# A change to a kernel

A Trainium2 kernel in Tile for eight cores. Each change is traced through the code before it is run; then its result is given, and at the end why.

## The inputs

From the reference program:

~~~python
D_MODEL = 1024
BATCH = 1
SEQ = 2048
DEPTH = 1
N_MIXERS = 2
D_RNN = 1280
LRU_BLOCKS = 16
LRU_BLOCK_W = D_RNN // LRU_BLOCKS
CONV_W = 4
LRU_C = 8.0
N_HEADS = 16
N_KV_HEADS = 4
HEAD_DIM = 64
GROUP = N_HEADS // N_KV_HEADS
WINDOW = 128
ATT_BLOCK = WINDOW
Q_DIM = N_HEADS * HEAD_DIM
KV_DIM = N_KV_HEADS * HEAD_DIM
QKV_DIM = Q_DIM + 2 * KV_DIM
N_GROUPS = 4
EXPERTS_PER_GROUP = 8
N_EXPERTS = N_GROUPS * EXPERTS_PER_GROUP
TOP_K = 2
D_EXPERT = 512
MOE_BLOCK = 128
ALPHA = (2 * DEPTH) ** 0.25
BETA = (8 * DEPTH) ** -0.25
LN_EPS = 1e-5
N_REC_LAYERS = (DEPTH + N_MIXERS - 1) // N_MIXERS
N_ATT_LAYERS = DEPTH // N_MIXERS
kernel_name = 'hybrid_rglru_swa_sink_alibi_hmoe'
~~~

The reference program's inputs, by name, type and shape, before any split over the cores:

~~~text
x: bfloat16 [1, 2048, 1024]
rec_w_in: bfloat16 [1, 1024, 2560]
rec_conv_w: bfloat16 [1, 4, 1280]
rec_conv_b: bfloat16 [1, 1280]
rec_w_r: bfloat16 [1, 16, 80, 80]
rec_b_r: bfloat16 [1, 1280]
rec_w_i: bfloat16 [1, 16, 80, 80]
rec_b_i: bfloat16 [1, 1280]
rec_lambda: bfloat16 [1, 1280]
rec_w_out: bfloat16 [1, 1280, 1024]
att_w_qkv: bfloat16 [0, 1024, 1536]
att_sinks: bfloat16 [0, 16]
att_w_o: bfloat16 [0, 1024, 1024]
moe_w_group: bfloat16 [1, 1024, 4]
moe_b_group: bfloat16 [1, 4]
moe_w_expert: bfloat16 [1, 1024, 32]
moe_b_expert: bfloat16 [1, 32]
moe_w1: bfloat16 [1, 32, 1024, 512]
moe_w3: bfloat16 [1, 32, 1024, 512]
moe_w2: bfloat16 [1, 32, 512, 1024]
ln_g: bfloat16 [1, 2, 1024]
ln_b: bfloat16 [1, 2, 1024]
~~~

## The kernel

This version passes the check below.

~~~python
import concourse.bass as bass
from concourse import mybir
from concourse.masks import make_identity
from concourse.libnrt import PhysicalAddress, get_dma_mask_from_physical, logical_to_physical_core_id
ACT = mybir.ActivationFunctionType
ALU = mybir.AluOpType
AX = mybir.AxisListType
BF = mybir.dt.bfloat16
F32 = mybir.dt.float32
U32 = mybir.dt.uint32
I32 = mybir.dt.int32
RG = [list(range(8))]
ALPHA = 2.0 ** 0.25
AHI = 1.1875
EPS = 1e-5
NM = 10
NK = 8
T = 256
CAP = 224
CORES = ("core_a", "core_b", "hbm")
def input_shard_spec():
    return {}
def kernel(tc, ins, outs):
    nc = tc.nc
    out = outs[0]
    pid = nc.partition_id()
    v, s, g, te = nc.vector, nc.scalar, nc.gpsimd, nc.tensor
    import contextlib
    with contextlib.ExitStack() as ctx:
        E = ctx.enter_context
        dp = E(tc.tile_pool(name="dram", bufs=1, space=bass.MemoryType.DRAM))
        pp = E(tc.tile_pool(name="psum", bufs=8, space=bass.MemoryType.PSUM))
        cp = E(tc.sbuf_pool(name="const", bufs=1))
        wk = E(tc.sbuf_pool(name="work", bufs=2))
        bp = E(tc.sbuf_pool(name="big", bufs=1))
        def B(name, shape, dt, kb, bufs=1):
            return bp.tile(shape, dt, name=name, offset=int(kb * 1024), bufs=bufs)
        def ps(shape, dt=F32):
            return pp.tile(shape, dt, tag="ps", name="ps")
        def after(a, b):
            tc.add_manual_dep(a.ins, b.ins.name, mybir.DependencyInfo(mybir.DependencyClass.Sync, mybir.DependencyReason.DATA), reason="issue order")
        xg = [dp.tile([1024, 1024], BF, name=f"xg{t}") for t in range(2)]
        send = [dp.tile([512, 1024], BF, name=f"send{t}") for t in range(2)]
        x_own = cp.tile([128, 2, 1024], BF, name="x_own")
        x1 = cp.tile([128, 2, 1024], BF, name="x1")
        idn = cp.tile([128, 128], BF, name="idn")
        tri = cp.tile([128, 128], BF, name="tri")
        trm = cp.tile([128, 128], BF, name="trm")
        ones = cp.tile([128, 128], BF, name="ones")
        wr = cp.tile([128, NK, 36], BF, name="wr")
        brow = cp.tile([1, 36], BF, name="brow")
        prm = cp.tile([128, 80], F32, name="prm")
        p1 = tc.sbuf_pool(name="p1", bufs=1)
        P1 = p1.__enter__()
        winx = B("winx", [128, NK, 1280], BF, 0)
        wing = B("wing", [128, NK, 1280], BF, 20)
        w1 = [B(f"w1_{e}", [128, NK, 512], BF, 40 + 8 * e) for e in range(4)]
        wout = B("wout", [128, NM, 1024], BF, 72)
        bd = B("bd", [128, 2, NM, 384], BF, 92)
        wri = B("wri", [80, 2, 16, 80], BF, 117)
        dg = B("dg", [128, 4, NM, 128], BF, 107)
        xh = B("xh", [3, 1024], BF, 141)
        praw = P1.tile([96, 128], BF, name="praw")
        warm = cp.tile([128, 512], BF, name="warm")
        v.memset(warm[:], 0.0)
        make_identity(nc, idn[:])
        wps = ps([128, 512])
        for i in range(9):
            te.matmul(wps[:], warm[:, 0:128], warm[:], start=True, stop=True)
        xs = ins["x"]
        for t in range(2):
            nc.sync.dma_start(out=x_own[:, t], in_=xs[0, bass.ds(pid * T + t * 128, 128), :])
        hoff = (pid * T + 2045) % 2048
        nc.scalar.dma_start(out=praw[0:40, :], in_=ins["rec_conv_w"][0].rearrange("k (m p) -> (k m) p", p=128))
        nc.scalar.dma_start(out=praw[40:50, :], in_=ins["rec_conv_b"][0].rearrange("(m p) -> m p", p=128))
        nc.scalar.dma_start(out=praw[50:60, :], in_=ins["rec_lambda"][0].rearrange("(m p) -> m p", p=128))
        nc.scalar.dma_start(out=xh[:], in_=xs[0, bass.ds(hoff, 3), :])
        wsrc = ins["rec_w_in"][0].rearrange("(k p) c -> p k c", p=128)
        nc.sync.dma_start(out=winx[:, :, 0:256], in_=wsrc[:, :, 1280:1536])
        nc.sync.dma_start(out=wri[:, 0], in_=ins["rec_w_r"][0].rearrange("n k j -> k n j"))
        nc.sync.dma_start(out=wri[:, 1], in_=ins["rec_w_i"][0].rearrange("n k j -> k n j"))
        nc.sync.dma_start(out=winx[:, :, 256:640], in_=wsrc[:, :, 1536:1920])
        for i, nm in enumerate(["rec_b_r", "rec_b_i"]):
            nc.scalar.dma_start(out=praw[60 + 10 * i:70 + 10 * i, :], in_=ins[nm][0].rearrange("(m p) -> m p", p=128))
        nc.sync.dma_start(out=winx[:, :, 640:896], in_=wsrc[:, :, 1920:2176])
        nc.sync.dma_start(out=winx[:, :, 896:1280], in_=wsrc[:, :, 2176:2560])
        nc.sync.dma_start(out=wing[:, :, 0:640], in_=wsrc[:, :, 0:640])
        nc.sync.dma_start(out=wing[:, :, 640:1280], in_=wsrc[:, :, 640:1280])
        nc.sync.dma_start(out=wout[:], in_=ins["rec_w_out"][0].rearrange("(m p) c -> p m c", p=128))
        nc.sync.dma_start(out=wr[:, :, 0:4], in_=ins["moe_w_group"][0].rearrange("(k p) c -> p k c", p=128))
        nc.sync.dma_start(out=wr[:, :, 4:36], in_=ins["moe_w_expert"][0].rearrange("(k p) c -> p k c", p=128))
        nc.sync.dma_start(out=brow[:, 0:4], in_=ins["moe_b_group"][0:1, :])
        nc.sync.dma_start(out=brow[:, 4:36], in_=ins["moe_b_expert"][0:1, :])
        w1l = lambda e: nc.sync.dma_start(out=w1[e][:], in_=ins["moe_w1"][0, bass.ds(pid * 4 + e, 1)].rearrange("o (k p) f -> p (o k) f", p=128))
        for e in range(3):
            w1l(e)
        zv = [send[a // 2][(a % 2) * 256:(a % 2) * 256 + 256, :].rearrange("(p t) d -> p (t d)", t=2) for a in range(4)]
        def zero_rows(a, dep=None):
            i = nc.sync.dma_start(out=zv[a].rearrange("p (a b) -> p a b", a=4), in_=warm[:].unsqueeze(1).to_broadcast([128, 4, 512]))
            if dep is not None:
                after(i, dep)
        zero_rows(2)
        zero_rows(3)
        ew = P1.tile([80, 336], BF, name="ew")
        g.memset(ew[:], 0.0)
        g.affine_select(out=ew[:], in_=ew[:], compare_op=ALU.not_equal, fill=1.0, base=128, pattern=[[-1, 336]], channel_multiplier=1)
        t16 = cp.tile([128, 16], F32, name="t16")
        v.memset(t16[:, 0:8], 1.0)
        v.memset(t16[:, 8:16], 0.0)
        m8 = cp.tile([128, 8], F32, name="m8")
        v.tensor_copy(m8[:], t16[:, bass.ds(8 - pid, 8)])
        hm = cp.tile([128, 1], F32, name="hm")
        v.tensor_copy(hm[:], m8[:, 0:1])
        xT = B("xT", [128, NK, T + 3], BF, 122)
        for t in range(2):
            px = ps([128, NK, 128], BF)
            for k in range(NK):
                te.transpose(px[:, k, :], x_own[:, t, k * 128:(k + 1) * 128], idn[:])
            v.tensor_copy(xT[:, :, 3 + t * 128:3 + (t + 1) * 128], px[:])
        pt = ps([128, 60], BF)
        te.transpose(pt[:], praw[0:60, :], idn[0:60, 0:60])
        v.tensor_copy(prm[:, 0:60], pt[:])
        lam = prm[:, 50:60]
        sp1 = P1.tile([128, 10], F32, name="sp1")
        sp2 = P1.tile([128, 10], F32, name="sp2")
        c1h = P1.tile([128, 10], F32, name="c1h")
        c256 = P1.tile([128, 10], F32, name="c256")
        s.activation(sp1[:], lam, ACT.Abs)
        s.activation(sp1[:], sp1[:], ACT.Exp, scale=-1.0)
        s.activation(sp1[:], sp1[:], ACT.Ln, bias=1.0)
        v.tensor_scalar(sp2[:], lam, -1.0, 0.0, ALU.mult, ALU.max)
        v.tensor_add(sp2[:], sp2[:], sp1[:])
        v.tensor_scalar(c1h[:], sp2[:], -4.0, 0.0, ALU.mult, ALU.add)
        v.tensor_scalar(c256[:], sp2[:], -4.0 * T, 0.0, ALU.mult, ALU.add)
        ph = ps([128, NK, 4], BF)
        for k in range(NK):
            te.transpose(ph[:, k, 0:3], xh[:, k * 128:(k + 1) * 128], idn[0:3, 0:3])
        v.tensor_scalar(xT[:, :, 0:3], ph[:, :, 0:3], hm[:], None, ALU.mult)
        cw = lambda k, m: prm[:, k * 10 + m:k * 10 + m + 1]
        cb = lambda m: prm[:, 40 + m:41 + m]
        for lo in range(0, NM, 2):
            g.memset(bd[:, :, lo:lo + 2, :], 0.0)
        xr = B("xr", [128, NM, T + 3], BF, 126.5)
        xc = B("xc", [128, NM, T], BF, 132)
        aa = B("aa", [128, NM, T], F32, 137)
        uu = B("uu", [128, NM, T], F32, 147)
        gx = B("gx", [128, NM, T], BF, 157)
        gt = B("gt", [128, NM, T], BF, 162)
        hh = B("hh", [128, NM, T], BF, 167)
        sr = P1.tile([128, NM], F32, name="sr")
        carry = P1.tile([128, 2, NM], F32, name="carry")
        hbr = P1.tile([128, 20], F32, name="hbr")
        def params():
            pt2 = ps([128, 80], BF)
            te.transpose(pt2[:], praw[0:80, :], idn[0:80, 0:80])
            v.tensor_scalar(hbr[:], pt2[:, 60:80], 0.5, 0.0, ALU.mult, ALU.add)
        def mk_dg(m):
            for k in range(4):
                if k % 2 and m > 1:
                    s.activation(dg[:, k, m, :], idn[:], ACT.Copy, scale=cw(k, m))
                else:
                    v.tensor_scalar(dg[:, k, m, :], idn[:], cw(k, m), None, ALU.mult)
        def mk_bd(mi):
            n0 = (128 * mi) // 80
            n1 = (128 * mi + 127) // 80
            nb = n1 - n0 + 1
            pb = ps([128, 2, nb * 80])
            for n in range(n0, n1 + 1):
                off = 128 - (80 * n - 128 * mi)
                te.matmul(pb[:, :, (n - n0) * 80:(n - n0 + 1) * 80], ew[:, off:off + 128], wri[:, :, n, :], start=True, stop=True)
            c0 = 80 * n0 - 128 * (mi - 1)
            (s.copy if mi % 2 else v.tensor_copy)(bd[:, :, mi, c0:c0 + 80 * nb], pb[:])
        def do_xr(m):
            pr = ps([128, T + 3])
            for k in range(NK):
                te.matmul(pr[:], winx[:, k, m * 128:(m + 1) * 128], xT[:, k, :], start=(k == 0), stop=(k == NK - 1))
            v.tensor_copy(xr[:, m, :], pr[:])
        def do_conv(m):
            pc = ps([128, T])
            for k in range(4):
                te.matmul(pc[:], dg[:, k, m, :], xr[:, m, k:k + T], start=(k == 0), stop=(k == 3))
            v.tensor_scalar(xc[:, m, :], pc[:], cb(m), None, ALU.add)
        def do_gates(m):
            g5 = (m // 5) * 5
            mis = [mi for mi in (m - 1, m, m + 1) if g5 <= mi < g5 + 5]
            pg = ps([128, 2, T])
            for w in range(2):
                for j, mi in enumerate(mis):
                    c0 = 128 * (m - mi + 1)
                    te.matmul(pg[:, w, :], bd[:, w, mi, c0:c0 + 128], xc[:, mi, :], start=(j == 0), stop=(j == len(mis) - 1))
            tr = P1.tile([128, T], F32, name="tr", bufs=2)
            ti = P1.tile([128, T], BF, name="ti", bufs=2)
            s.activation(tr[:], pg[:, 0, :], ACT.Tanh, bias=hbr[:, m:m + 1], scale=0.5, accum_out=sr[:, m:m + 1])
            s.activation(ti[:], pg[:, 1, :], ACT.Tanh, bias=hbr[:, 10 + m:11 + m], scale=0.5)
            s.activation(aa[:, m, :], tr[:], ACT.Exp, bias=c1h[:, m:m + 1], scale=c1h[:, m:m + 1])
            g.tensor_tensor(uu[:, m, :], aa[:, m, :], aa[:, m, :], ALU.mult)
            v.scalar_tensor_tensor(gx[:, m, :], ti[:], 1.0, xc[:, m, :], ALU.add, ALU.mult)
        carried = []
        def do_scan(m):
            (g if m < 5 or m in (6, 8) else v).tensor_tensor(uu[:, m, :], uu[:, m, :], gx[:, m, :], ALU.mult)
            hs = P1.tile([128, T], F32, name="hs", bufs=2)
            v.tensor_tensor_scan(hs[:], aa[:, m, :], uu[:, m, :], 0.0, ALU.mult, ALU.add)
            last = (v if m == 9 else g).tensor_copy(carry[:, 1, m:m + 1], hs[:, T - 1:T])
            carried.append(last)
        sqb = P1.tile([128, 1], F32, name="sqb")
        v.memset(sqb[:], 0.25 * (1.0 + 2.0 ** -22))
        def do_sqrt(lo, hi):
            s.activation(uu[:, lo:hi, :], uu[:, lo:hi, :], ACT.Sqrt, scale=-0.25, bias=sqb[:])
            for m in range(lo, hi):
                do_scan(m)
        man = tc.manual_schedule(engines={mybir.EngineType.PE, mybir.EngineType.Activation})
        man.__enter__()
        mk_dg(0)
        mk_dg(1)
        for m in range(NM + 3):
            if m in (2, 4):
                for mi in range(5):
                    mk_bd(mi + (5 if m == 4 else 0))
            if m < NM:
                do_xr(m)
            if m + 2 < NM:
                mk_dg(m + 2)
            if m == 1:
                params()
            if 0 <= m - 1 < NM:
                do_conv(m - 1)
            if 0 <= m - 3 < NM:
                do_gates(m - 3)
            if m - 3 == 4:
                do_sqrt(0, 5)
        at = P1.tile([128, NM], F32, name="at")
        v.tensor_mul(at[:], sr[:], c1h[:])
        v.tensor_add(at[:], at[:], c256[:])
        s.activation(carry[:, 0, :], at[:], ACT.Exp)
        do_sqrt(5, 8)
        do_sqrt(8, 10)
        call = B("call", [128, 8, 2 * NM], F32, 117)
        with tc.collective(replica_groups=RG, shared_outs=[call[:]], sems=1) as cc:
            inc = cc.remote_dma_broadcast_einops(call[:], carry[:].rearrange("p a m -> p (a m)"), remote_sem=cc.sems[0], repeat="R p f -> S p R f")
            cc.wait_inc(cc.sems[0], inc, acquire=[call[:]])
        for m in range(NM):
            pq = ps([128, T])
            for k in range(NK):
                te.matmul(pq[:], wing[:, k, m * 128:(m + 1) * 128], xT[:, k, :][:, 3:T + 3], start=(k == 0), stop=(k == NK - 1))
            s.activation(gt[:, m, :], pq[:], ACT.Gelu_apprx_tanh)
        man.__exit__(None, None, None)
        g.memset(ones[:], 1.0)
        g.memset(tri[:], 0.0)
        g.affine_select(out=tri[:], in_=tri[:], compare_op=ALU.is_ge, fill=1.0, base=0, pattern=[[-1, 128]], channel_multiplier=1)
        g.tensor_scalar(trm[:], tri[:], -1.0, None, ALU.add)
        it8 = cp.tile([128, 8], F32, name="it8")
        g.iota(it8[:], pattern=[[1, 8]], base=0, channel_multiplier=0, allow_small_or_imprecise_dtypes=True)
        thr8 = cp.tile([128, 8], F32, name="thr8")
        g.iota(thr8[:], pattern=[[4, 8]], base=0, channel_multiplier=0, allow_small_or_imprecise_dtypes=True)
        idA = cp.tile([128, 2, 128], BF, name="idA")
        v.tensor_scalar(idA[:, 0, :], idn[:], AHI, None, ALU.mult)
        v.tensor_scalar(idA[:, 1, :], idn[:], ALPHA - AHI, None, ALU.mult)
        vc = cp.tile([128, 4, 2, 16], BF, name="vc")
        g.iota(vc[:, :, 0, :], pattern=[[0, 4], [0, 16]], base=0, channel_multiplier=1, allow_small_or_imprecise_dtypes=True)
        g.iota(vc[:, :, 1, :].rearrange("p j (c k) -> p j c k", k=2), pattern=[[0, 4], [1, 8], [0, 2]], base=0, channel_multiplier=0, allow_small_or_imprecise_dtypes=True)
        vo = cp.tile([128, 8, 2], BF, name="vo")
        g.iota(vo[:], pattern=[[1, 8], [0, 2]], base=-8, channel_multiplier=0, allow_small_or_imprecise_dtypes=True)
        nm8 = cp.tile([128, 8], F32, name="nm8")
        v.tensor_scalar(nm8[:], m8[:], -1.0, 1.0, ALU.mult, ALU.add)
        pj = cp.tile([128, 4], F32, name="pj")
        v.tensor_scalar(pj[:], it8[:, 0:4], 0.0, None, ALU.add)
        v.scalar_tensor_tensor(pj[:], it8[:, bass.ds(pid, 1)].to_broadcast([128, 4]), 4.0, pj[:], ALU.mult, ALU.add)
        scm = cp.tile([128, 4, 8], F32, name="scm")
        g.memset(scm[:], 1.0)
        g.memset(scm[:, :, 0:1], 0.0)
        gb0 = B("gb0", [128, 2, 1024], BF, 100)
        for i, nm in enumerate(["ln_g", "ln_b"]):
            nc.sync.dma_start(out=gb0[:, i, :], in_=ins[nm][0, 0].partition_broadcast(128))
        w3 = [B(f"w3_{e}", [128, NK, 512], BF, 8 * e) for e in range(4)]
        w3src = lambda e: ins["moe_w3"][0, bass.ds(pid * 4 + e, 1)].rearrange("o (k p) f -> p (o k) f", p=128)
        ca = P1.tile([128, NM, 8], F32, name="ca")
        ch = P1.tile([128, NM, 8], F32, name="ch")
        co = P1.tile([128, NM, 8], F32, name="co")
        cv = call[:].rearrange("p r (a m) -> p a m r", a=2)
        m8b = m8[:].unsqueeze(1).to_broadcast([128, NM, 8])
        nm8b = nm8[:].unsqueeze(1).to_broadcast([128, NM, 8])
        got = v.tensor_tensor(ca[:], cv[:, 0], m8b, ALU.mult)
        after(w1l(3), carried[-1])
        for e in range(3):
            after(nc.sync.dma_start(out=w3[e][:], in_=w3src(e)), carried[-1])
        v.tensor_tensor(ca[:], ca[:], nm8b, ALU.add)
        v.memset(ca[:, :, 0:1], 0.0)
        v.tensor_tensor(ch[:], cv[:, 1], m8b, ALU.mult)
        v.tensor_tensor_scan(co[:].rearrange("p m r -> p (m r)"), ca[:].rearrange("p m r -> p (m r)"), ch[:].rearrange("p m r -> p (m r)"), 0.0, ALU.mult, ALU.add)
        def layer_norm(zs, tmp, dst, gb):
            st = wk.tile([128, 2, 6], F32, name="st")
            mv = wk.tile([128, 2], F32, name="mv")
            rs = wk.tile([128, 1], F32, name="rs")
            for h in range(2):
                v.bn_stats(st[:, h, :], zs[h][:])
            v.bn_aggr(mv[:], st[:])
            v.tensor_scalar(rs[:], mv[:, 1:2], EPS, None, ALU.add)
            s.activation(rs[:], rs[:], ACT.Sqrt)
            for h in range(2):
                hs_ = slice(h * 512, (h + 1) * 512)
                v.scalar_tensor_tensor(tmp[:, hs_], zs[h][:], mv[:, 0:1], gb[:, 0, hs_], ALU.subtract, ALU.mult)
                if h == 0:
                    v.reciprocal(rs[:], rs[:])
                end = v.scalar_tensor_tensor(dst[:, hs_], tmp[:, hs_], rs[:], gb[:, 1, hs_], ALU.mult, ALU.add)
            return end
        def residual(src):
            zs = [ps([128, 512]) for _ in range(2)]
            for h in range(2):
                for w in range(2):
                    te.matmul(zs[h][:], idA[:, w, :], src[:, h * 512:(h + 1) * 512], start=(w == 0), stop=False)
            return zs
        z1 = [B(f"z1_{t}", [128, 1024], F32, 92 + 4 * t) for t in range(2)]
        x1T = [B(f"x1T{t}", [128, NK, 128], BF, 163 + 2 * t) for t in range(2)]
        it128 = cp.tile([128, 128, 16], BF, name="it128")
        g.iota(it128[:], pattern=[[1, 128], [0, 16]], base=1, channel_multiplier=0, allow_small_or_imprecise_dtypes=True)
        inf = [cp.tile([128, 8, 2], F32, name=f"inf{t}") for t in range(2)]
        info = [cp.tile([128, 2], F32, name=f"info{t}") for t in range(2)]
        gate = cp.tile([128, 2, 2], F32, name="gate")
        P2box = []
        rts, sl, sx, mk_at, x1T_at = [[None] * 2 for _ in range(5)]
        def router(t):
            px = ps([128, NK, 128], BF)
            for k in range(NK):
                te.transpose(px[:, k, :], x1[:, t, k * 128:(k + 1) * 128], idn[:])
            s.copy(x1T[t][:, 0:4, :], px[:, 0:4, :])
            x1T_at[t] = v.tensor_copy(x1T[t][:, 4:8, :], px[:, 4:8, :])
            yield
            pl = ps([128, 36])
            te.matmul(pl[:], ones[0:1, :], brow[:], start=True, stop=False)
            for k in range(NK):
                te.matmul(pl[:], x1T[t][:, k, :], wr[:, k, :], start=False, stop=(k == NK - 1))
            lg = wk.tile([128, 8], F32, name="lg")
            gm = wk.tile([128, 8], F32, name="gm")
            gi = wk.tile([128, 8], U32, name="gi")
            gf = wk.tile([128, 1], F32, name="gf")
            pen = wk.tile([128, 4], F32, name="pen")
            le = wk.tile([128, 4, 8], F32, name="le")
            lef = le[:].rearrange("p a b -> p (a b)")
            em = wk.tile([128, 8], F32, name="em")
            ei = wk.tile([128, 8], U32, name="ei")
            g.memset(lg[:], -3.0e38)
            v.tensor_copy(lg[:, 0:4], pl[:, 0:4])
            v.max(out=gm[:], in_=lg[:])
            v.max_index(out=gi[:], in_max=gm[:], in_values=lg[:])
            v.tensor_copy(gf[:], gi[:, 0:1])
            v.tensor_scalar(pen[:], it8[:, 0:4], gf[:], -3.0e38, ALU.not_equal, ALU.mult)
            v.tensor_tensor(le[:], pl[:, 4:36].rearrange("p (a b) -> p a b", a=4), pen[:].unsqueeze(2).to_broadcast([128, 4, 8]), ALU.add)
            v.max(out=em[:], in_=lef)
            v.max_index(out=ei[:], in_max=em[:], in_values=lef)
            v.tensor_copy(info[t][:], ei[:, 0:2])
            rts[t] = (lg, gm, em)
            yield
        def gates(t, lg, gm, em):
            gs = wk.tile([128, 1], F32, name="gs")
            ge = wk.tile([128, 4], F32, name="ge")
            d = wk.tile([128, 2], F32, name="d")
            e2 = wk.tile([128, 1], F32, name="e2")
            dn = wk.tile([128, 1], F32, name="dn")
            v.tensor_scalar(d[:, 0:1], gm[:, 0:1], -1.0, None, ALU.mult)
            v.tensor_sub(d[:, 1:2], em[:, 1:2], em[:, 0:1])
            after(s.activation(ge[:], lg[:, 0:4], ACT.Exp, bias=d[:, 0:1], accum_out=gs[:]), silu_at[-1])
            after(s.activation(e2[:], d[:, 1:2], ACT.Exp), silu_at[-1])
            v.scalar_tensor_tensor(dn[:], e2[:], 1.0, gs[:], ALU.add, ALU.mult)
            v.reciprocal(gate[:, t, 0:1], dn[:])
            v.tensor_mul(gate[:, t, 1:2], gate[:, t, 0:1], e2[:])
        def to_slots(vals, ohl):
            acc = ps([128, 8])
            vf = vals[:].rearrange("p j f c -> p (j f) c")
            for i in range(16):
                te.matmul(acc[:], ohl[:, :, i], vf[:, :, i], start=(i == 0), stop=(i == 15))
            return acc[:].rearrange("p (j f) -> p j f", j=4)
        def slots(t):
            P2 = P2box[0]
            Mk = P2.tile([128, 4, 16], BF, name=f"Mk{t}")
            mk_i = v.tensor_tensor(Mk[:], inf[t][:].rearrange("p r k -> p (r k)").unsqueeze(1).to_broadcast([128, 4, 16]), pj[:].unsqueeze(2).to_broadcast([128, 4, 16]), ALU.is_equal)
            Mkv = Mk[:].rearrange("p j (c k) -> p k j c", k=2)
            M = P2.tile([128, 4, 8], BF, name=f"M{t}")
            v.tensor_tensor(M[:], Mkv[:, 0], Mkv[:, 1], ALU.add)
            Mf = M[:].rearrange("p j c -> p (j c)")
            cum = P2.tile([128, 32], BF, name=f"cum{t}")
            v.tensor_tensor_scan(cum[:], scm[:].rearrange("p j c -> p (j c)"), Mf, 0.0, ALU.mult, ALU.add)
            pos = ps([128, 4, 8])
            posf = pos[:].rearrange("p j c -> p (j c)")
            te.matmul(posf, trm[:], Mf, start=True, stop=False)
            te.matmul(posf, ones[:], cum[:], start=False, stop=True)
            mk_at[t] = mk_i
            yield
            MkV = P2.tile([128, 4, 2, 16], BF, name=f"MkV{t}")
            for f in range(2):
                v.tensor_tensor(MkV[:, :, f, :], Mk[:], vc[:, :, f, :], ALU.mult)
            pk4 = P2.tile([128, 4, 8, 2], F32, name=f"pk4{t}")
            for k in range(2):
                v.scalar_tensor_tensor(pk4[:, :, :, k], pos[:], 1.0, Mkv[:, k], ALU.add, ALU.mult)
            pk = P2.tile([128, 16], F32, name=f"pk{t}")
            v.tensor_reduce(pk[:], pk4[:].rearrange("p j c k -> p (c k) j"), AX.X, ALU.add)
            lane = P2.tile([128, 16], BF, name=f"lane{t}")
            v.tensor_scalar(lane[:], pk[:], 200.0, None, ALU.min)
            ohl = B(f"ohl{t}", [128, 128, 16], BF, 92 + 4 * t)
            for a in range(2):
                cs = slice(8 * a, 8 * a + 8)
                v.tensor_tensor(ohl[:, :, cs], it128[:, :, cs], lane[:, cs].unsqueeze(1).to_broadcast([128, 128, 8]), ALU.is_equal)
            yield
            pidx = to_slots(MkV, ohl)
            gidf = P2.tile([128, 4], F32, name=f"gidf{t}")
            gidx = P2.tile([128, 4], U32, name=f"gidx{t}")
            v.tensor_copy(gidf[:], pidx[:, :, 0])
            v.scalar_tensor_tensor(gidx[:], pidx[:, :, 1], 128.0, gidf[:], ALU.mult, ALU.add)
            sl[t] = (Mk, M, ohl, gidx)
            yield
        def return_rows(t, Mk, M, ohl):
            P2 = P2box[0]
            Mkv = Mk[:].rearrange("p j (c k) -> p k j c", k=2)
            MT2 = P2.tile([128, 2, 8], BF, name=f"MT2{t}")
            MT = P2.tile([128, 8], BF, name=f"MT{t}")
            v.tensor_tensor(MT2[:], M[:, 0:2, :], M[:, 2:4, :], ALU.add)
            v.tensor_tensor(MT[:], MT2[:, 0, :], MT2[:, 1, :], ALU.add)
            poh = ps([128, 8])
            te.matmul(poh[:], tri[:], MT[:], start=True, stop=True)
            V0 = P2.tile([128, 8], F32, name=f"V0{t}")
            v.tensor_reduce(V0[:], Mkv[:, 0].rearrange("p j c -> p c j"), AX.X, ALU.add)
            MkW = P2.tile([128, 4, 2, 16], BF, name=f"MkW{t}")
            v.tensor_tensor(MkW[:, :, 0, :], Mk[:], vo[:].rearrange("p r k -> p (r k)").unsqueeze(1).to_broadcast([128, 4, 16]), ALU.mult)
            pof = P2.tile([128, 8, 2], F32, name=f"pof{t}")
            v.tensor_copy(pof[:, :, 0], poh[:])
            v.tensor_tensor(pof[:, :, 1], poh[:], V0[:], ALU.add)
            pofv = pof[:].rearrange("p c k -> p (c k)")
            ovf = P2.tile([128, 16], F32, name=f"ovf{t}")
            v.tensor_scalar(ovf[:], pofv, 64.0, 4096.0, ALU.is_ge, ALU.mult)
            pob = P2.tile([128, 16], BF, name=f"pob{t}")
            v.tensor_tensor(pob[:], pofv, ovf[:], ALU.max)
            v.tensor_tensor(MkW[:, :, 1, :], Mk[:], pob[:].unsqueeze(1).to_broadcast([128, 4, 16]), ALU.mult)
            yield
            psx = to_slots(MkW, ohl)
            sif = P2.tile([128, 2, 4], F32, name=f"sif{t}")
            v.tensor_scalar(sif[:, 0], psx[:, :, 0], 8.0, 64.0, ALU.add, ALU.mult)
            v.tensor_copy(sif[:, 1], psx[:, :, 1])
            sidx = P2.tile([128, 4], U32, name=f"sidx{t}")
            v.tensor_tensor(sidx[:], sif[:, 0], sif[:, 1], ALU.add)
            sx[t] = sidx
            yield
        xq = [[B(f"xq{t}{e}", [128, 1024], BF, 72 + 8 * t + 2 * e) for e in range(4)] for t in range(2)]
        xTg = [[B(f"xTg{t}{e}", [128, NK, 128], BF, 139 + 8 * t + 2 * e) for e in range(4)] for t in range(2)]
        hT = [[B(f"hT{t}{e}", [128, 4, 128], BF, 155 + 4 * t + e) for e in range(4)] for t in range(2)]
        w2 = [B(f"w2_{e}", [128, 4, 1024], BF, 107 + 8 * e) for e in range(4)]
        w2src = lambda e: ins["moe_w2"][0, bass.ds(pid * 4 + e, 1)].rearrange("o (k p) f -> p (o k) f", p=128)
        def w2_load(e, dep):
            after(nc.sync.dma_start(out=w2[e][:], in_=w2src(e)), dep)
        def gather(t, gidx):
            for e in range(4):
                i = g.indirect_dma_start(out=xq[t][e][:], out_offset=None, in_=xg[t][:], in_offset=bass.IndirectOffsetOnAxis(ap=gidx[:, e:e + 1], axis=0))
            return i
        def turn(t, e):
            px = ps([128, NK, 128], BF)
            for k in range(NK):
                te.transpose(px[:, k, :], xq[t][e][:, k * 128:(k + 1) * 128], idn[:])
            s.copy(xTg[t][e][:, 0:4, :], px[:, 0:4, :])
            v.tensor_copy(xTg[t][e][:, 4:8, :], px[:, 4:8, :])
        def up(t, e, a=0, z=4):
            for mt in range(a, z):
                p13 = ps([128, 2, 128])
                for w, ww in enumerate((w1, w3)):
                    for k in range(NK):
                        te.matmul(p13[:, w, :], ww[e][:, k, mt * 128:(mt + 1) * 128], xTg[t][e][:, k, :], start=(k == 0), stop=(k == NK - 1))
                sg = P2box[0].tile([128, 128], F32, name="sg", bufs=2)
                silu_at.append(s.activation(sg[:], p13[:, 0, :], ACT.Silu))
                v.tensor_tensor(hT[t][e][:, mt, :], sg[:], p13[:, 1, :], ALU.mult)
        sc, silu_at = [[], []], []
        def down(t, e, sidx):
            yq = P2box[0].tile([128, 1024], BF, name="yq", bufs=3)
            for h in range(2):
                py = ps([128, 512])
                for kt in range(4):
                    te.matmul(py[:], hT[t][e][:, kt, :], w2[e][:, kt, h * 512:(h + 1) * 512], start=(kt == 0), stop=(kt == 3))
                (v.tensor_copy if h else s.copy)(yq[:, h * 512:(h + 1) * 512], py[:])
            i = g.indirect_dma_start(out=send[t][:], out_offset=bass.IndirectOffsetOnAxis(ap=sidx[:, e:e + 1], axis=0), in_=yq[:], in_offset=None, bounds_check=511, oob_is_err=False)
            for o in sc[t]:
                tc.declare_no_dep(i.ins, o.ins, reason="the slots of a core have distinct return rows")
            sc[t].append(i)
        W = [B(f"W{t}", [128, 4, 128], BF, 163 + 2 * t) for t in range(2)]
        itr = B("itr", [128, 4, 8, 16], F32, 167)
        rcv = [B(f"rcv{t}", [128, 4, 1024], BF, 72 + 8 * t) for t in range(2)]
        fin = [B(f"fin{t}", [128, 1024], BF, 88 + 2 * t) for t in range(2)]
        def owner_rows(t):
            P2 = P2box[0]
            ge9 = P2.tile([128, 2, 9], F32, name=f"ge9{t}")
            D8 = P2.tile([128, 2, 8], F32, name=f"D8{t}")
            ec = P2.tile([128, 2], F32, name=f"ec{t}")
            v.memset(ge9[:], 0.0)
            v.tensor_tensor(ge9[:, :, 0:8], info[t][:].unsqueeze(2).to_broadcast([128, 2, 8]), thr8[:].unsqueeze(1).to_broadcast([128, 2, 8]), ALU.is_ge)
            v.tensor_tensor(D8[:], ge9[:, :, 0:8], ge9[:, :, 1:9], ALU.subtract)
            v.tensor_reduce(ec[:], ge9[:, :, 1:8], AX.X, ALU.add)
            Db = P2.tile([128, 8], BF, name=f"Db{t}")
            v.tensor_tensor(Db[:], D8[:, 0], D8[:, 1], ALU.add)
            po8 = ps([128, 8])
            te.matmul(po8[:], tri[:], Db[:], start=True, stop=True)
            pw = P2.tile([128, 2, 8], F32, name=f"pw{t}")
            v.tensor_tensor(pw[:], D8[:], po8[:].unsqueeze(1).to_broadcast([128, 2, 8]), ALU.mult)
            opos = P2.tile([128, 2], F32, name=f"opos{t}")
            v.tensor_reduce(opos[:], pw[:], AX.X, ALU.add)
            same = P2.tile([128, 1], F32, name=f"same{t}")
            v.tensor_tensor(same[:], ec[:, 0:1], ec[:, 1:2], ALU.is_equal)
            v.tensor_tensor(opos[:, 1:2], opos[:, 1:2], same[:], ALU.add)
            oo2 = P2.tile([128, 2], F32, name=f"oo2{t}")
            v.tensor_scalar(oo2[:], opos[:], 64.0, 8192.0, ALU.is_ge, ALU.mult)
            v.tensor_tensor(opos[:], opos[:], oo2[:], ALU.add)
            v.scalar_tensor_tensor(opos[:], ec[:], 64.0, opos[:], ALU.mult, ALU.add)
            itf = itr[:].rearrange("p q r c -> p (q r c)")
            wa = B(f"wa{t}", [128, 512], BF, 104 + t)
            wb = B(f"wb{t}", [128, 512], BF, 106)
            v.tensor_scalar(wa[:], itf, opos[:, 0:1], gate[:, t, 0:1], ALU.is_equal, ALU.mult)
            v.tensor_scalar(wb[:], itf, opos[:, 1:2], gate[:, t, 1:2], ALU.is_equal, ALU.mult)
            v.tensor_tensor(wa[:], wa[:], wb[:], ALU.add)
            return wa
        def owner_turn(t, wa):
            px = ps([128, 4, 128], BF)
            for c in range(4):
                te.transpose(px[:, c, :], wa[:, c * 128:(c + 1) * 128], idn[:])
            v.tensor_copy(W[t][:], px[:])
        def give_back(t):
            with tc.collective(replica_groups=RG, shared_outs=[rcv[t][:]], sems=1, stream=f"y{t}") as cc:
                inc = cc.remote_dma_broadcast_einops(rcv[t][:].rearrange("p q d -> p (q d)"), send[t][:].rearrange("(s q) d -> s (q d)", q=4), remote_sem=cc.sems[0], rearrange="R (S p) f -> S (R p) f")
                cc.wait_inc(cc.sems[0], inc, acquire=[rcv[t][:]])
        def combine(t):
            zs = residual(x1[:, t, :])
            for h in range(2):
                for c in range(4):
                    te.matmul(zs[h][:], W[t][:, c, :], rcv[t][:, c, h * 512:(h + 1) * 512], start=False, stop=(c == 3))
            z2 = B(f"z2{t}", [128, 1024], F32, 92 + 4 * t)
            layer_norm(zs, z2, fin[t], gb1)
        allo = [B(f"allo{t}", [128, 8, 1024], BF, 40 + 16 * t) for t in range(2)]
        ov = out[0].rearrange("(r t p) d -> t p r d", r=8, t=2)
        def collect(t, parts):
            cw = 1024 // parts
            with tc.collective(replica_groups=RG, shared_outs=[allo[t][:]], sems=parts, stream=f"o{t}") as cc:
                for arm in tc.SwitchCoreId([mybir.EngineType.Pool, mybir.EngineType.SP], n=128):
                    rank = arm.logical % 8
                    node = arm.node_id_4
                    phys = [logical_to_physical_core_id(arm.logical - rank + r, node) for r in range(8)]
                    masks = [get_dma_mask_from_physical(phys[r], phys[0]) for r in range(8)]
                    if rank:
                        pa = PhysicalAddress.from_phys(phys[0], node_id=node)
                        for i in range(parts):
                            cs = slice(i * cw, (i + 1) * cw)
                            cc.remote_dma(allo[t][:, rank, cs], fin[t][:, cs], remote_sem=cc.sems[i], pid=pa.pnc, routing_id=pa.rid, dma_engine_mask=masks[rank])
                    else:
                        cc.wait_entry_barrier(synchronizes=[allo[t][:]])
                        nc.sync.dma_start(out=ov[t, :, 0], in_=fin[t][:])
                        for i in range(parts):
                            cs = slice(i * cw, (i + 1) * cw)
                            cc.wait_inc(cc.sems[i], sum(bin(m).count("1") for m in masks[1:]), acquire=[allo[t][:, :, cs]])
                            nc.sync.dma_start(out=ov[t, :, 1:8, cs], in_=allo[t][:, 1:8, cs])
        pI = cp.tile([128, 2, 16], I32, name="pI")
        cI = cp.tile([128, 24], F32, name="cI")
        grp = cp.tile([128, 24], BF, name="grp")
        it32 = cp.tile([128, 32], F32, name="it32")
        g.iota(it32[:], pattern=[[1, 32]], base=0, channel_multiplier=0, allow_small_or_imprecise_dtypes=True)
        g.iota(pI[:], pattern=[[0, 2], [0, 16]], base=0, channel_multiplier=1)
        g.iota(cI[:, 0:8], pattern=[[16, 8]], base=0, channel_multiplier=0, allow_small_or_imprecise_dtypes=True)
        g.iota(cI[:, 8:24], pattern=[[64, 2], [2, 8]], base=0, channel_multiplier=0, allow_small_or_imprecise_dtypes=True)
        v.tensor_scalar(pI[:, 0, :], pI[:, 0, :], 0x70, None, ALU.bitwise_and)
        v.tensor_scalar(pI[:, 1, :], pI[:, 1, :], 0x4E, None, ALU.bitwise_and)
        v.tensor_tensor(grp[:, 0:8], pI[:, 0, 0:8], cI[:, 0:8], ALU.is_equal)
        v.tensor_tensor(grp[:, 8:24], pI[:, 1, :], cI[:, 8:24], ALU.is_equal)
        v.tensor_scalar(grp[:, 0:8], grp[:, 0:8], 0.5, None, ALU.mult)
        oh = [B(f"oh{t}", [128, 32, 16], BF, 100 + t) for t in range(2)]
        def one_hot(t):
            v.tensor_tensor(oh[t][:], inf[t][:].rearrange("p r k -> p (r k)").unsqueeze(1).to_broadcast([128, 32, 16]), it32[:].unsqueeze(2).to_broadcast([128, 32, 16]), ALU.is_equal)
        def surplus():
            P2 = P2box[0]
            pc = ps([128, 8])
            for t in range(2):
                of = oh[t][:].rearrange("p e c -> p (e c)")
                for c in range(4):
                    te.matmul(pc[:, 4 * t + c:4 * t + c + 1], of[:, c * 128:(c + 1) * 128], ones[:, 0:1], start=True, stop=True)
            nt = P2.tile([128, 8], BF, name="nt")
            v.tensor_copy(nt[:], pc[:])
            pg = ps([8, 24])
            te.matmul(pg[:], nt[:], grp[:], start=True, stop=True)
            mx = P2.tile([8, 1], F32, name="mx")
            v.tensor_reduce(mx[:], pg[:], AX.X, ALU.max)
            ex = P2.tile([8, 1], BF, name="ex")
            v.tensor_scalar(ex[:], mx[:], 64.0, None, ALU.is_gt)
            pf = ps([1, 1])
            te.matmul(pf[:], ex[:], ones[0:8, 0:1], start=True, stop=True)
            fl = P2.tile([1, 1], I32, name="fl")
            v.tensor_copy(fl[:], pf[:])
            return fl
        def every_expert(fl):
            with tc.If(nc.values_load(fl[0:1, 0:1], min_val=0, max_val=8) > 0):
                acc = B("acc", [128, 2, 1024], F32, 92)
                cnt = B("cnt", [128, 1], F32, 76)
                v.memset(acc[:], 0.0)
                v.memset(cnt[:], 0.0)
                with tc.For_i(0, 32, 1) as e:
                    wd = [B(f"wd{i}", [128, NK, 512], BF, 139 + 8 * i) for i in range(2)]
                    wd2 = B("wd2", [128, 4, 1024], BF, 155)
                    for w, nm in zip(wd, ("moe_w1", "moe_w3")):
                        nc.sync.dma_start(out=w[:], in_=ins[nm][0, bass.ds(e, 1)].rearrange("o (k p) f -> p (o k) f", p=128))
                    nc.sync.dma_start(out=wd2[:], in_=ins["moe_w2"][0, bass.ds(e, 1)].rearrange("o (k p) f -> p (o k) f", p=128))
                    hit = B("hit", [128, 2, 2], F32, 77)
                    ge = B("ge", [128, 2], F32, 78)
                    for t in range(2):
                        v.scalar_tensor_tensor(hit[:, t, :], info[t][:], cnt[:], gate[:, t, :], ALU.is_equal, ALU.mult)
                    v.tensor_reduce(ge[:], hit[:], AX.X, ALU.add)
                    for t in range(2):
                        hd = B(f"hd{t}", [128, 4, 128], BF, 72 + t)
                        for mt in range(4):
                            p13 = ps([128, 2, 128])
                            for w in range(2):
                                for k in range(NK):
                                    te.matmul(p13[:, w, :], wd[w][:, k, mt * 128:(mt + 1) * 128], x1T[t][:, k, :], start=(k == 0), stop=(k == NK - 1))
                            sd = B("sd", [128, 128], F32, 74)
                            s.activation(sd[:], p13[:, 0, :], ACT.Silu)
                            v.tensor_tensor(hd[:, mt, :], sd[:], p13[:, 1, :], ALU.mult)
                        for h in range(2):
                            hs_ = slice(h * 512, (h + 1) * 512)
                            py = ps([128, 512])
                            for kt in range(4):
                                te.matmul(py[:], hd[:, kt, :], wd2[:, kt, hs_], start=(kt == 0), stop=(kt == 3))
                            v.scalar_tensor_tensor(acc[:, t, hs_], py[:], ge[:, t:t + 1], acc[:, t, hs_], ALU.mult, ALU.add)
                    v.tensor_scalar(cnt[:], cnt[:], 1.0, None, ALU.add)
                for t in range(2):
                    v.scalar_tensor_tensor(x1[:, t, :], acc[:, t, :], 1.0 / ALPHA, x1[:, t, :], ALU.mult, ALU.add)
                v.memset(gate[:], 0.0)
        def warm_up(n):
            wp = ps([128, 512])
            for i in range(n):
                te.matmul(wp[:], warm[:, 0:128], warm[:], start=True, stop=True)
        man = tc.manual_schedule(engines={mybir.EngineType.PE, mybir.EngineType.DVE, mybir.EngineType.Pool})
        man.__enter__()
        zs1 = [residual(x_own[:, t, :]) for t in range(2)]
        for t in range(2):
            for m in range(NM):
                if t == 0:
                    v.tensor_tensor_scan(hh[:, m, :], aa[:, m, :], uu[:, m, :], co[:, m, 7:8], ALU.mult, ALU.add)
                    (v if m % 3 == 2 or m == 9 else g).tensor_tensor(hh[:, m, :], hh[:, m, :], gt[:, m, :], ALU.mult)
                for h in range(2):
                    te.matmul(zs1[t][h][:], hh[:, m, t * 128:(t + 1) * 128], wout[:, m, h * 512:(h + 1) * 512], start=False, stop=(m == NM - 1))
        after(nc.sync.dma_start(out=w3[3][:], in_=w3src(3)), layer_norm(zs1[0], z1[0], x1[:, 0, :], gb0))
        with tc.collective(replica_groups=RG, shared_outs=[xg[0][:], xg[1][:], inf[0][:], inf[1][:]], sems=4, stream="x") as cc:
            def send_x(t, a, z):
                return cc.remote_dma_broadcast_einops(xg[t][:, a:z].rearrange("(r p) d -> r p d", r=8), x1[:, t, a:z], remote_sem=cc.sems[2 * t], repeat="R p d -> S R p d")
            def wait_x(t, inc):
                cc.wait_inc(cc.sems[2 * t], inc, acquire=[xg[t][:]])
            def send_info(t):
                return cc.remote_dma_broadcast_einops(inf[t][:].rearrange("p r k -> p (r k)"), info[t][:], remote_sem=cc.sems[2 * t + 1], repeat="R p k -> S p (R k)")
            def wait_info(t, inc):
                cc.wait_inc(cc.sems[2 * t + 1], inc, acquire=[inf[t][:]])
            x_inc = send_x(0, 0, 512)
            for _ in router(0):
                pass
            i_inc = send_info(0)
            x_inc += send_x(0, 512, 1024)
            wait_info(0, i_inc)
            wait_x(0, x_inc)
            p1.__exit__(None, None, None)
            P2box.append(E(tc.sbuf_pool(name="p2", bufs=1, reuse_waits="tile")))
            for _ in slots(0):
                pass
            w2_load(0, mk_at[0])
            gather(0, sl[0][3])
            layer_norm(zs1[1], z1[1], x1[:, 1, :], gb0)
            x_inc = send_x(1, 0, 1024)
            warm_up(8)
            man.__exit__(None, None, None)
            man = tc.manual_schedule(engines={mybir.EngineType.PE, mybir.EngineType.Pool, mybir.EngineType.DVE, mybir.EngineType.Activation})
            man.__enter__()
            turn(0, 0)
            up(0, 0, 0, 2)
            r1 = router(1)
            next(r1)
            turn(0, 1)
            up(0, 0, 2, 3)
            next(r1)
            wait_info(1, send_info(1))
            wait_x(1, x_inc)
            up(0, 0, 3, 4)
            up(0, 1, 0, 1)
            turn(0, 2)
            rr0 = return_rows(0, *sl[0][:3])
            next(rr0)
            up(0, 1, 1, 4)
            next(rr0)
            up(0, 2, 0, 1)
            s1 = slots(1)
            next(s1)
            w2_load(1, mk_at[1])
            for a in range(2):
                zero_rows(a, mk_at[1])
                w2_load(2 + a, mk_at[1])
            for t in range(2):
                one_hot(t)
            turn(0, 3)
            up(0, 2, 1, 4)
            next(s1)
            up(0, 3, 0, 1)
            next(s1)
            gather(1, sl[1][3])
            rr1 = return_rows(1, *sl[1][:3])
            flag = surplus()
            up(0, 3, 1, 3)
            next(rr1)
            up(0, 3, 3, 4)
            next(rr1)
            for t in range(2):
                gates(t, *rts[t])
        gb1 = B("gb1", [128, 2, 1024], BF, 169)
        for i, nm in enumerate(["ln_g", "ln_b"]):
            after(nc.sync.dma_start(out=gb1[:, i, :], in_=ins[nm][0, 1].partition_broadcast(128)), mk_at[1])
        g.iota(itr[:], pattern=[[1, 4], [64, 8], [4, 16]], base=0, channel_multiplier=0, allow_small_or_imprecise_dtypes=True)
        for e in range(4):
            down(0, e, sx[0])
        every_expert(flag)
        give_back(0)
        wa0 = owner_rows(0)
        turn(1, 0)
        turn(1, 1)
        up(1, 0)
        owner_turn(0, wa0)
        up(1, 1)
        turn(1, 2)
        turn(1, 3)
        combine(0)
        up(1, 2)
        wa1 = owner_rows(1)
        up(1, 3)
        collect(0, 1)
        owner_turn(1, wa1)
        for e in range(4):
            down(1, e, sx[1])
        give_back(1)
        warm_up(26)
        combine(1)
        man.__exit__(None, None, None)
        collect(1, 2)
~~~

## The check

Each version is built for the chip and then run in the instruction-level simulator with its race detector on. The run must end, and the outputs must be finite and agree with the reference within bounds. A version can fail by a data race, a semaphore race, a deadlock, NaN or inf, wrong values, a read of memory that it has not written, or a refusal by the build. The simulator fills memory that was never written with NaN and refuses most reads of bytes that still belong to an earlier tile. Tile gives a tile its slot at its first write; tiles of one tag take their slots in the order in which the code first writes them, while other ready work may be reordered; a deadlock over slots is found when the kernel is built.

## Change 1, to the kernel above

~~~diff
--- before.py
+++ after.py
@@ -358,8 +358,8 @@
             dn = wk.tile([128, 1], F32, name="dn")
             v.tensor_scalar(d[:, 0:1], gm[:, 0:1], -1.0, None, ALU.mult)
             v.tensor_sub(d[:, 1:2], em[:, 1:2], em[:, 0:1])
-            after(s.activation(ge[:], lg[:, 0:4], ACT.Exp, bias=d[:, 0:1], accum_out=gs[:]), silu_at[-1])
-            after(s.activation(e2[:], d[:, 1:2], ACT.Exp), silu_at[-1])
+            s.activation(ge[:], lg[:, 0:4], ACT.Exp, bias=d[:, 0:1], accum_out=gs[:])
+            s.activation(e2[:], d[:, 1:2], ACT.Exp)
             v.scalar_tensor_tensor(dn[:], e2[:], 1.0, gs[:], ALU.add, ALU.mult)
             v.reciprocal(gate[:, t, 0:1], dn[:])
             v.tensor_mul(gate[:, t, 1:2], gate[:, t, 0:1], e2[:])
@@ -379,12 +379,12 @@
             Mf = M[:].rearrange("p j c -> p (j c)")
             cum = P2.tile([128, 32], BF, name=f"cum{t}")
             v.tensor_tensor_scan(cum[:], scm[:].rearrange("p j c -> p (j c)"), Mf, 0.0, ALU.mult, ALU.add)
+            mk_at[t] = mk_i
+            yield
             pos = ps([128, 4, 8])
             posf = pos[:].rearrange("p j c -> p (j c)")
             te.matmul(posf, trm[:], Mf, start=True, stop=False)
             te.matmul(posf, ones[:], cum[:], start=False, stop=True)
-            mk_at[t] = mk_i
-            yield
             MkV = P2.tile([128, 4, 2, 16], BF, name=f"MkV{t}")
             for f in range(2):
                 v.tensor_tensor(MkV[:, :, f, :], Mk[:], vc[:, :, f, :], ALU.mult)
@@ -414,12 +414,13 @@
             MT = P2.tile([128, 8], BF, name=f"MT{t}")
             v.tensor_tensor(MT2[:], M[:, 0:2, :], M[:, 2:4, :], ALU.add)
             v.tensor_tensor(MT[:], MT2[:, 0, :], MT2[:, 1, :], ALU.add)
-            poh = ps([128, 8])
-            te.matmul(poh[:], tri[:], MT[:], start=True, stop=True)
             V0 = P2.tile([128, 8], F32, name=f"V0{t}")
             v.tensor_reduce(V0[:], Mkv[:, 0].rearrange("p j c -> p c j"), AX.X, ALU.add)
             MkW = P2.tile([128, 4, 2, 16], BF, name=f"MkW{t}")
             v.tensor_tensor(MkW[:, :, 0, :], Mk[:], vo[:].rearrange("p r k -> p (r k)").unsqueeze(1).to_broadcast([128, 4, 16]), ALU.mult)
+            yield
+            poh = ps([128, 8])
+            te.matmul(poh[:], tri[:], MT[:], start=True, stop=True)
             pof = P2.tile([128, 8, 2], F32, name=f"pof{t}")
             v.tensor_copy(pof[:, :, 0], poh[:])
             v.tensor_tensor(pof[:, :, 1], poh[:], V0[:], ALU.add)
@@ -462,9 +463,9 @@
                     for k in range(NK):
                         te.matmul(p13[:, w, :], ww[e][:, k, mt * 128:(mt + 1) * 128], xTg[t][e][:, k, :], start=(k == 0), stop=(k == NK - 1))
                 sg = P2box[0].tile([128, 128], F32, name="sg", bufs=2)
-                silu_at.append(s.activation(sg[:], p13[:, 0, :], ACT.Silu))
+                s.activation(sg[:], p13[:, 0, :], ACT.Silu)
                 v.tensor_tensor(hT[t][e][:, mt, :], sg[:], p13[:, 1, :], ALU.mult)
-        sc, silu_at = [[], []], []
+        sc = [[], []]
         def down(t, e, sidx):
             yq = P2box[0].tile([128, 1024], BF, name="yq", bufs=3)
             for h in range(2):
@@ -491,14 +492,15 @@
             v.tensor_reduce(ec[:], ge9[:, :, 1:8], AX.X, ALU.add)
             Db = P2.tile([128, 8], BF, name=f"Db{t}")
             v.tensor_tensor(Db[:], D8[:, 0], D8[:, 1], ALU.add)
+            same = P2.tile([128, 1], F32, name=f"same{t}")
+            v.tensor_tensor(same[:], ec[:, 0:1], ec[:, 1:2], ALU.is_equal)
+            yield
             po8 = ps([128, 8])
             te.matmul(po8[:], tri[:], Db[:], start=True, stop=True)
             pw = P2.tile([128, 2, 8], F32, name=f"pw{t}")
             v.tensor_tensor(pw[:], D8[:], po8[:].unsqueeze(1).to_broadcast([128, 2, 8]), ALU.mult)
             opos = P2.tile([128, 2], F32, name=f"opos{t}")
             v.tensor_reduce(opos[:], pw[:], AX.X, ALU.add)
-            same = P2.tile([128, 1], F32, name=f"same{t}")
-            v.tensor_tensor(same[:], ec[:, 0:1], ec[:, 1:2], ALU.is_equal)
             v.tensor_tensor(opos[:, 1:2], opos[:, 1:2], same[:], ALU.add)
             oo2 = P2.tile([128, 2], F32, name=f"oo2{t}")
             v.tensor_scalar(oo2[:], opos[:], 64.0, 8192.0, ALU.is_ge, ALU.mult)
@@ -510,12 +512,12 @@
             v.tensor_scalar(wa[:], itf, opos[:, 0:1], gate[:, t, 0:1], ALU.is_equal, ALU.mult)
             v.tensor_scalar(wb[:], itf, opos[:, 1:2], gate[:, t, 1:2], ALU.is_equal, ALU.mult)
             v.tensor_tensor(wa[:], wa[:], wb[:], ALU.add)
-            return wa
-        def owner_turn(t, wa):
+            yield
             px = ps([128, 4, 128], BF)
             for c in range(4):
                 te.transpose(px[:, c, :], wa[:, c * 128:(c + 1) * 128], idn[:])
             v.tensor_copy(W[t][:], px[:])
+            yield
         def give_back(t):
             with tc.collective(replica_groups=RG, shared_outs=[rcv[t][:]], sems=1, stream=f"y{t}") as cc:
                 inc = cc.remote_dma_broadcast_einops(rcv[t][:].rearrange("p q d -> p (q d)"), send[t][:].rearrange("(s q) d -> s (q d)", q=4), remote_sem=cc.sems[0], rearrange="R (S p) f -> S (R p) f")
@@ -565,6 +567,7 @@
         oh = [B(f"oh{t}", [128, 32, 16], BF, 100 + t) for t in range(2)]
         def one_hot(t):
             v.tensor_tensor(oh[t][:], inf[t][:].rearrange("p r k -> p (r k)").unsqueeze(1).to_broadcast([128, 32, 16]), it32[:].unsqueeze(2).to_broadcast([128, 32, 16]), ALU.is_equal)
+        flag = []
         def surplus():
             P2 = P2box[0]
             pc = ps([128, 8])
@@ -574,17 +577,20 @@
                     te.matmul(pc[:, 4 * t + c:4 * t + c + 1], of[:, c * 128:(c + 1) * 128], ones[:, 0:1], start=True, stop=True)
             nt = P2.tile([128, 8], BF, name="nt")
             v.tensor_copy(nt[:], pc[:])
+            yield
             pg = ps([8, 24])
             te.matmul(pg[:], nt[:], grp[:], start=True, stop=True)
             mx = P2.tile([8, 1], F32, name="mx")
             v.tensor_reduce(mx[:], pg[:], AX.X, ALU.max)
             ex = P2.tile([8, 1], BF, name="ex")
             v.tensor_scalar(ex[:], mx[:], 64.0, None, ALU.is_gt)
+            yield
             pf = ps([1, 1])
             te.matmul(pf[:], ex[:], ones[0:8, 0:1], start=True, stop=True)
             fl = P2.tile([1, 1], I32, name="fl")
             v.tensor_copy(fl[:], pf[:])
-            return fl
+            flag.append(fl)
+            yield
         def every_expert(fl):
             with tc.If(nc.values_load(fl[0:1, 0:1], min_val=0, max_val=8) > 0):
                 acc = B("acc", [128, 2, 1024], F32, 92)
@@ -665,67 +671,80 @@
             man.__exit__(None, None, None)
             man = tc.manual_schedule(engines={mybir.EngineType.PE, mybir.EngineType.Pool, mybir.EngineType.DVE, mybir.EngineType.Activation})
             man.__enter__()
+            U = lambda e, mt, z=None: up(0, e, mt, z or mt + 1)
             turn(0, 0)
-            up(0, 0, 0, 2)
-            r1 = router(1)
+            U(0, 0, 2)
+            r1, rr0, s1, rr1, sur = router(1), return_rows(0, *sl[0][:3]), slots(1), None, surplus()
             next(r1)
             turn(0, 1)
-            up(0, 0, 2, 3)
+            U(0, 2)
             next(r1)
-            wait_info(1, send_info(1))
+            i_inc = send_info(1)
+            wait_info(1, i_inc)
             wait_x(1, x_inc)
-            up(0, 0, 3, 4)
-            up(0, 1, 0, 1)
+            U(0, 3)
+            U(1, 0)
+            next(rr0)
             turn(0, 2)
-            rr0 = return_rows(0, *sl[0][:3])
+            U(1, 1)
             next(rr0)
-            up(0, 1, 1, 4)
-            next(rr0)
-            up(0, 2, 0, 1)
-            s1 = slots(1)
             next(s1)
             w2_load(1, mk_at[1])
             for a in range(2):
                 zero_rows(a, mk_at[1])
                 w2_load(2 + a, mk_at[1])
-            for t in range(2):
-                one_hot(t)
+            U(1, 2)
+            next(s1)
+            U(1, 3)
+            U(2, 0)
+            next(rr0)
             turn(0, 3)
-            up(0, 2, 1, 4)
-            next(s1)
-            up(0, 3, 0, 1)
+            U(2, 1, 3)
             next(s1)
             gather(1, sl[1][3])
             rr1 = return_rows(1, *sl[1][:3])
-            flag = surplus()
-            up(0, 3, 1, 3)
             next(rr1)
-            up(0, 3, 3, 4)
+            U(2, 3)
+            for t in range(2):
+                one_hot(t)
+            U(3, 0)
             next(rr1)
+            U(3, 1)
+            next(sur)
+            U(3, 2)
+            next(sur)
+            next(rr1)
+            U(3, 3)
+            next(sur)
+            own = [owner_rows(t) for t in range(2)]
             for t in range(2):
                 gates(t, *rts[t])
+                next(own[t])
         gb1 = B("gb1", [128, 2, 1024], BF, 169)
         for i, nm in enumerate(["ln_g", "ln_b"]):
             after(nc.sync.dma_start(out=gb1[:, i, :], in_=ins[nm][0, 1].partition_broadcast(128)), mk_at[1])
         g.iota(itr[:], pattern=[[1, 4], [64, 8], [4, 16]], base=0, channel_multiplier=0, allow_small_or_imprecise_dtypes=True)
         for e in range(4):
             down(0, e, sx[0])
-        every_expert(flag)
+        every_expert(flag[0])
         give_back(0)
-        wa0 = owner_rows(0)
         turn(1, 0)
+        next(own[0])
+        up(1, 0, 0, 2)
         turn(1, 1)
-        up(1, 0)
-        owner_turn(0, wa0)
-        up(1, 1)
+        up(1, 0, 2, 4)
+        next(own[0])
+        up(1, 1, 0, 2)
+        next(own[1])
         turn(1, 2)
+        up(1, 1, 2, 4)
         turn(1, 3)
+        up(1, 2, 0, 2)
+        next(own[1])
         combine(0)
-        up(1, 2)
-        wa1 = owner_rows(1)
+        up(1, 2, 2, 4)
         up(1, 3)
         collect(0, 1)
-        owner_turn(1, wa1)
         for e in range(4):
             down(1, e, sx[1])
         give_back(1)
~~~

### Trace

1. The diff, in order.
 - `gates`: both `after(..., silu_at[-1])` edges go, and the two Exp activations stay (tiles `ge`, `gs`, `e2`, `d`).
 - `slots`: the first `yield` moves before `pos` (tag `ps`).
 - `return_rows`: `poh` moves behind a new `yield`, giving three yields.
 - `up` and `sc`: the list `silu_at` goes.
 - `owner_rows`: becomes a generator, `same` moves up, and the transposes of `owner_turn` into `W[t]` are its last stage.
 - `surplus`: becomes a generator that appends `fl` to the list `flag`.
 - Main sequence: `U`, staged `next` calls, `one_hot` later, and `own` started before `every_expert`.
 - Tail: `wa1` and `W[1]` are made before `combine(0)`, and `up(1, ...)` is split.

2. Names. Does anything still read `silu_at`, `owner_turn`, `wa0` or `wa1`? `silu_at` was used in `gates`, `up` and its definition, all edited. `owner_turn` and the `wa` names lose their calls in the tail hunk. `flag = []` is defined before `surplus` appends, and `every_expert(flag[0])` takes the tile. The five-name assignment has five values, `rr1` being None until `rr1 = return_rows(1, *sl[1][:3])`. Closed.

3. Stage counts, run by hand.
 - `s1` has three yields. Its nexts come after `U(1, 1)`, after `U(1, 2)` and after `U(2, 1, 3)`. The third sets `sl[1]`, and `gather(1, sl[1][3])` follows it.
 - `mk_at[1]` is set before the first yield, and `w2_load(1, mk_at[1])` follows that.
 - `rr0` is advanced after `U(1, 0)`, `U(1, 1)` and `U(2, 0)`, so `sx[0]` is set before `down(0, e, sx[0])`.
 - `rr1` is advanced after its creation, after `U(3, 0)` and after `U(3, 2)`, so `sx[1]` is set.
 - `sur` is advanced after `U(3, 1)`, `U(3, 2)` and `U(3, 3)`, and the third appends `fl`.
 - `own[0]`: in the gates loop, after `turn(1, 0)`, after `up(1, 0, 2, 4)`. `own[1]`: in the loop, after `up(1, 1, 0, 2)`, after `up(1, 2, 0, 2)`. Three each, so both `W` tiles are written before the `combine` that reads them.

4. Coverage of `up`. With `U(e, mt, z)` as `up(0, e, mt, z or mt + 1)`: expert 0 gets 0-1, 2, 3; expert 1 gets 0, 1, 2, 3; expert 2 gets 0, 1-2, 3; expert 3 gets 0, 1, 2, 3. Second half: `up(1,0)` 0-1 and 2-3, `up(1,1)` likewise, `up(1,2)` likewise, `up(1,3)` whole. Each `turn(t, e)` precedes the first `up` of its expert: `turn(0, 2)` before `U(2, 0)`, `turn(0, 3)` before `U(3, 0)`, `turn(1, 2)` before `up(1, 2, 0, 2)`. All 16 `hT` pieces per `t` are written once.

5. Does `owner_rows` read `gate` before the fallback's `v.memset(gate[:], 0.0)`? The first stage reads `info[t]`, `thr8` and its own P2 tiles only. `wa` and `wb`, which take `gate[:, t, 0:1]` and `gate[:, t, 1:2]`, stand in stage two, and `next(own[0])` for it follows `every_expert(flag[0])`. A zeroed gate therefore still reaches `wa`. `itr` is likewise written by `g.iota(itr[:]...)` before that stage. This closes on program order, from which Tile derives the dependencies.

6. Fixed offsets, since `W[1]` and `wa1` are written earlier than before.
 - `W[t]` at 163+2t KiB takes 1 KiB over `x1T[t]`. The last reader of `x1T` is the loop in `every_expert`, ahead of both writes.
 - `wa0` is 104-105, `wa1` 105-106, each `wb` 106-107. `w2_0` begins at 107 and `gb0` ends at 104. `wb1` follows the read of `wb0` in the DVE order, through `v.tensor_tensor(wa[:], wa[:], wb[:], ALU.add)`.
 - `oh0` and `oh1` (1 KiB each, 100-102) are written later than before; `gb0` was last read in `layer_norm(zs1[1], ...)`. `acc` covers 92-100, the place of `ohl`, last read by the third stage of `rr1`, before the If.
 - `z2` for t=0 (92-96) does not meet `wa1`.
No read of an older tile's bytes follows.

7. PSUM slots: can the eight slots of tag `ps` lock? `pos`, `poh`, `po8`, `pc`, `pg`, `pf` and the owner's `px` are each written and read within one stage; before, `pos` was held across a yield. Example around `next(s1)` stage two: PE writes `pos`, DVE reads it through `pk4`, and the following `p13` of `U(1, 3)` takes another slot. Every reader of a slot comes earlier in its engine's program order than anything needing that slot's reuse. `zs` of `combine(0)` holds two slots as before. No cycle.

8. Order on DVE and across cores. Stage one of `s1` reads `inf[1]` and now stands before the third stage of `rr0`. DVE may wait there for the remote arrival. `send_info(1)` stands after `next(r1)` and before it on every core, so no core's send needs a DVE instruction behind the blocked one. `wait_info(1, i_inc)` uses the same semaphore and the increment returned by its own send; the earlier `i_inc` was already consumed. Sends and waits keep their order, so no new semaphore race.

9. Dropping the Sync edges to the Silu. Activation is in the manual schedule, so the Exps stay after the printed Silus. Their operands are `lg` and `d`, ordered by DVE writes; `lg`, `gm` and `em` have `bufs=2` for two routers, so both sets live until `gates`. The edges guarded no memory. A table switch costs time only, as the Trainium skill's ScalarE page says a load is put before every activation that needs it.

10. P2 tiles. Names per `t` and shapes are unchanged; `D8`, `ec`, `Db` and `same` only live across the If, as `gate` and `info` do. `bufs=1` with one allocation per name asks for no second slot. Stage two of `return_rows` writes `MkW[:, :, 1, :]` before `to_slots` reads it.

11. Operands. No instruction gains a new operand or memory; all are moved lines with their engines.

12. Weighing. No fault is found. The riskiest new access is the early `W[1]` write and its `gate` read, closed by its place after `every_expert(flag[0])`. The next is the DVE wait on `inf[1]`, closed by `send_info(1)` before it. The forecast is a pass.

Verdict before the run: it passes the check (chance of passing: 89 in 100).

### Result

The version passed the check.

## Why change 1 passed

A near version deadlocked:

~~~text
concourse.bass_interp.DeadlockException: Deadlock detected!
Tile allo1_886 (needed by I-2785, InstRemoteDMABroadcastHostgenTriggerAnt from kernel.py::536) is waiting for a slot of tag 'offset=57344 bytes=16384 bufs=1 align_bytes=32' of pool 'big' (bufs=1); live tiles on the bytes of that tag's free slots: w1_2_135, w1_3_136.
Tile wd2_1775 (needed by I-1756, BassTileConditionalBlock from kernel.py::595) is waiting for a slot of tag 'offset=158720 bytes=8192 bufs=1 align_bytes=32' of pool 'big' (bufs=1); live tiles on the bytes of that tag's free slots: hT00_866, hT01_867, hT02_868, hT03_869.
[cut]
~~~

From that version to this one:

~~~diff
--- before.py
+++ after.py
@@ -725,15 +725,14 @@
             after(nc.sync.dma_start(out=gb1[:, i, :], in_=ins[nm][0, 1].partition_broadcast(128)), mk_at[1])
         g.iota(itr[:], pattern=[[1, 4], [64, 8], [4, 16]], base=0, channel_multiplier=0, allow_small_or_imprecise_dtypes=True)
-        every_expert(flag[0])
         for e in range(4):
             down(0, e, sx[0])
-            if e == 2:
-                next(own[0])
+        every_expert(flag[0])
         give_back(0)
         turn(1, 0)
+        next(own[0])
         up(1, 0, 0, 2)
-        next(own[0])
         turn(1, 1)
         up(1, 0, 2, 4)
+        next(own[0])
         up(1, 1, 0, 2)
         next(own[1])
~~~

One place that breaks when reordered is the `down` loop standing ahead of `every_expert(flag[0])`. `wd2` is at 155 KiB (158720 bytes) and 8192 bytes long, so it covers 155 to 163 KiB, where all eight `hT` tiles of 1 KiB lie. The four of the first half are read last by `te.matmul(py[:], hT[t][e][:, kt, :], ...)` in `down(0, e, sx[0])`. `man` fixes the order on PE, so with the loop first these reads, and the release of `hT`, precede the If that writes `wd2`. The second half's `hT` is written only by `up(1, ...)`, after the If.

The near version calls `every_expert(flag[0])` first. `wd2` then needs bytes whose readers stand behind the If on PE. Its message names both sides: `wd2_1775`, needed by the conditional block, waits at offset 158720, with `hT00_866` to `hT03_869` live. `allo1_886` (56 to 72 KiB) waits on `w1_2_135` and `w1_3_136`, whose last readers are `up(1, 2, ...)` and `up(1, 3)`, also behind the If on PE, so it is likely a consequence.

The rule comes from code and message: a tile gets its bytes only after earlier tiles there are released. The moved `next(own[0])` calls do not appear in the printed part of the message.

On a chip. No chip run of this version is shown, and a pass in the simulator leaves that open.

The trace in hindsight. The forecast was right. Steps 3 and 4 recount correctly (three stages each, 16 `hT` pieces per half), and step 5 rightly places the `gate` read behind the If. The deciding place was not tested: step 6 checks `acc` and `x1T` against the If but not `wd2` over `hT`, and step 7's "No cycle" covers only the PSUM tag. Step 12 therefore names a lesser risk, the `W[1]` write. The pass settles, for the simulator, the doubts over the DVE wait on `inf[1]` in step 8 and the removed Exp edges in step 9.

To carry over. When calls move around a conditional block in a manually ordered kernel, lay the byte range of each fixed-offset tile written inside the block over the tiles still live, and check that their last readers stand ahead of the block on that engine.
